# A change to a kernel

A Trainium2 kernel in raw Bass. Each change is traced through the code before it is run; then its result is given, and at the end why.

## The inputs

From the reference program:

~~~python
D_MODEL = 2048
BATCH = 1
SEQ = 512
DEPTH = 2
N_MIXERS = 2
ROPE_THETA = 500000.0
NORM_EPS = 1e-6
BLOCK = 128
POS_OFFSET_MAX = 1024
NEG_INF = -1e30
MLA_HEADS = 16
MLA_Q_RANK = 512
MLA_KV_RANK = 512
MLA_NOPE = 128
MLA_ROPE = 64
MLA_V = 128
MLA_WIDTH = MLA_HEADS * MLA_V
MLA_IN = MLA_Q_RANK + MLA_KV_RANK + MLA_ROPE + MLA_WIDTH
SWA_Q_HEADS = 32
SWA_KV_HEADS = 4
SWA_GROUP = SWA_Q_HEADS // SWA_KV_HEADS
SWA_HEAD_DIM = 64
SWA_WINDOW = 128
SWA_ROPE_DIM = SWA_HEAD_DIM // 4
SWA_WIDTH = SWA_Q_HEADS * SWA_HEAD_DIM
SWA_KV_WIDTH = SWA_KV_HEADS * SWA_HEAD_DIM
SWA_IN = SWA_WIDTH + 2 * SWA_KV_WIDTH + SWA_WIDTH
N_MLA = (DEPTH + 1) // 2
N_SWA = DEPTH // 2
DEPTH_2 = 1
CHUNK = 64
D_MIX = D_MODEL
SB_WIDTH = D_MIX // 2
LRU_WIDTH = D_MIX - SB_WIDTH
SB_HEAD_DIM = 128
SB_HEADS = SB_WIDTH // SB_HEAD_DIM
LRU_BLOCKS = 8
LRU_BLOCK_DIM = LRU_WIDTH // LRU_BLOCKS
CONV_WIDTH = 4
LRU_C = 8.0
Q_BLOCK = 128
EPS = 1e-6
D_IN = 4 * SB_WIDTH + 2 * LRU_WIDTH
def setup_inputs(seed=0):
    out = dict(first_inputs(seed))
    for name, value in second_inputs(seed + 1).items():
        if name != "x":
            out[name + "_2"] = value
    return out
def setup_inputs(seed=0):
    import zlib
    import numpy as np
    out = dict(_drawn_inputs(seed))
    spreads = {}
    factors = {'layer_norm': 3.785,
     'mla_q_norm': 8.0,
     'mla_kv_norm': 7.579,
     'swa_sinks': 6.419,
     'norm_gain_2': 5.326,
     'q_norm_gain_2': 8.0,
     'k_norm_gain_2': 8.0,
     'conv_b_2': 9.647,
     'lru_b_a_2': 64.0,
     'lru_b_x_2': 64.0}
    for name, (base, spread) in spreads.items():
        noise = np.random.default_rng([zlib.crc32(name.encode()), seed]).standard_normal(out[name].shape)
        drawn = base * np.exp(spread * noise) if base else spread * noise
        out[name] = __import__('jax').numpy.asarray(drawn.astype(out[name].dtype))
    for name, factor in factors.items():
        out[name] = (out[name] * factor).astype(out[name].dtype)
    return out
~~~

## The kernel

This version passes the check below. Parts that the changes do not touch are left out, as marked.

~~~python
from contextlib import ExitStack
import numpy as np
import concourse.bass as bass
from concourse import mybir
from concourse.alu_op_type import AluOpType as ALU
F32 = mybir.dt.float32
F32R = mybir.dt.float32r
I32 = mybir.dt.int32
ACT = mybir.ActivationFunctionType
AX = mybir.AxisListType
P = 128
S = 512
D = 2048
KC = D // P
NB = S // P
# ... lines 16 to 35 left out
GATHER = 2 * 7 * P
# ... lines 37 to 40 left out
PHASES = {"load": (1, 0, 0), "in": (1, 1, 9), "mla": (H1 + 1, H1, 2), "out1": (KC // 2 - 1, KC // 2, 2),
          "angles2": (1, 0, 0), "norm2": (1, 0, 0), "kv": (1, 1, 4), "swa": (PAIRS + 1, PAIRS, 2),
# ... lines 43 to 47 left out
    at = 0
# ... lines 49 to 62 left out
BEFORE = {1: ("mla", H1, 0), 2: ("swa", PAIRS, 1), 3: ("stick", H3, 5)}
# ... lines 64 to 68 left out
STEPS = {
    "load": {
        "A": ("hi0 hi1 hi2 hi3 hi4 hi5 hi6 hi7 hi8 hi9 hi10 hi11 hi12 hi13 hi14 hi15 sq0 sq1 sq2 sq3 sq4 sq5 sq6 "
              "sq7 sq8 sq9 sq10 sq11 sq12 sq13 sq14 sq15").split(),
        "V": ("zeros lo0 lo1 lo2 lo3 lo4 lo5 lo6 lo7 lo8 lo9 lo10 lo11 lo12 lo13 lo14 lo15 pos sum1 sum2 sum3 sum4 "
              "sum5 sum6 sum7 sum8 sum9 sum10 sum11 sum12 sum13 sum14 sum15").split(),
        "G": "zero".split(),
    },
    "in": {
        "T": "norm norms fold norm_tok".split(),
        "A": ("root hi0 sq0 hi1 sq1 hi2 sq2 table rope_sin hi3 sq3 hi4 sq4 rope_cos hi5 sq5 hi6 sq6 hi7 sq7 k_low "
              "kt_hi root_kv kr_hi root_tok").split(),
        "V": ("rstd ev0 lo0 z1 z2 ev1 lo1 a00 a01 a02 a03 a04 a05 a06 a07 r0 ev2 lo2 ev3 lo3 scaled ev4 lo4 ev5 lo5 "
              "ev6 lo6 ev7 lo7 k_sum0 k_sum1 ev8 kt_lo rkv kr_lo rstd_tok scale").split(),
        "G": "sum0 sum1 sum2 sum3 sum4 sum5 sum6 sum7".split(),
    },
    "mla": {
        "T": "s3 s2 s1 s0 t3 t2 t1 t0 values pv".split(),
        "A": "exp3 exp2 exp1 exp0 pt_hi3 pt_hi2 pt_hi1 pt_hi0 tanh turned_hi0 turned_hi1 qa_hi qb_hi v_hi0 v_hi1 v_hi2 v_hi3 kn_hi qn_hi".split(),
        "V": ("mask3 top3 minus3 mask2 top2 mask1 top1 mask0 top0 minus inv3 norm3 inv0 norm2 norm1 norm0 turned pt_lo3 "
              "pt_lo2 pt_lo1 pt_lo0 gate v_lo0 v_lo1 v_lo2 v_lo3 q_cos q_sin0 q_sin1 q_sin2 q_sin3 qr kn_ev qa_lo "
              "qb_lo kn_lo qn_lo y silu").split(),
        "G": "turned_lo0 turned_lo1".split(),
    },
    "out1": {
        "A": "sq0 sq1".split(),
        "V": "x0 x1".split(),
        "G": "sum0 sum1".split(),
    },
    "angles2": {
        "B": "cos sin".split(),
        "W": "pos sinks a00 a01 a02 a03 a04 a05 a06 a07 r0 a10 a11 a12 a13 a14 a15 a16 a17 r1".split(),
    },
    "norm2": {
        "A": "hi0 hi1 hi2 hi3 hi4 hi5 hi6 hi7 hi8 hi9 hi10 hi11 sq0 hi12 hi13 hi14 hi15 sq1".split(),
        "V": "lo0 lo1 lo2 lo3 lo4 lo5 lo6 lo7 lo8 lo9 lo10 lo11 x0 x1 lo12 lo13 lo14 lo15".split(),
        "G": "sum0 sum1".split(),
    },
    "kv": {
        "T": "norm dup0 dup1 dup2 dup3 rstd_tok v0 v1".split(),
        "A": "root dup k_hi0 k_hi1 kd_hi0 kd_hi1 kd_hi2 kd_hi3 v_hi0 v_hi1".split(),
        "V": ("rstd ev0 k_lo0 ev1 k_lo1 ev2 k_sin0 k_cos0 kr0 kd_lo0 k_sin1 k_cos1 kr1 kd_lo1 k_sin2 k_cos2 kr2 "
              "kd_lo2 k_sin3 k_cos3 kr3 kd_lo3 ev3 scale v_lo0 v_lo1").split(),
    },
    "swa": {
        "T": "s00 s01 s10 s11 pv_prev0 pv_prev1 t00 t01 t10 t11 pv0 pv1".split(),
        "A": ("exp00 exp01 exp02 exp03 sink0 exp10 exp11 exp12 exp13 sink1 norm0 norm1 tanh low_prev0 low_prev1 pt_hi00 "
              "pt_hi01 pt_hi10 pt_hi11 q_hi0 q_hi1 turned_hi y_low0 y_low1").split(),
# ... lines 117 to 123 stand in the diff
        "V": "x0 x1".split(),
        "G": "sum0 sum_f0 sum1 sum_f1".split(),
    },
    "norm3": {
        "T": "norm norm_b".split(),
        "A": ("hi0 hi1 hi2 hi3 hi4 hi5 hi6 hi7 hi8 hi9 hi10 hi11 sq0 sq_f0 hi12 hi13 hi14 hi15 sq1 sq_f1 root "
              "root_b ones abs exp").split(),
        "V": ("gains lo0 lo1 lo2 lo3 lo4 lo5 lo6 lo7 lo8 lo9 lo10 lo11 x0 x1 lo12 lo13 lo14 lo15 rstd mean_a mean_b "
              "rstd_a rstd_b rate0 rate1 rate2 rate3 rate4 rate5 rate6 rate7 rate8 rate9 rate10 rate11 rate12 "
              "rate13 rate14 rate15 rate16 rate17 rate18 rate19 rate20 rate21 rate22").split(),
        "G": "sum0 sum_f0 sum1 sum_f1".split(),
    },
    "stick": {
        "T": "z3 z2 z1 z0 t3 t2 t1 t0 lru pv q_norm k_norm vt".split(),
        "A": ("tanh_s abs3 exp3 abs2 exp2 abs1 exp1 abs0 exp0 ln3 ln2 ln1 ln0 weights3 tanh_e weights2 pt_hi3_e "
              "pt_hi2_e weights1 weights0 xc_hi w_hi pt_hi3 pt_hi2 pt_hi1 pt_hi0 tanh_l turned_hi tanh_r tanh_i q_sq q_sq_hi "
              "a tanh_a m q_root q_hi k_sq k_sq_hi k_root k_hi v_hi").split(),
        "V": ("gate silu_s sp3 seen3 after3 log_w3 masked3 sp2 seen2 after2 log_w2 masked2 sp1 seen1 after1 log_w1 "
              "masked1 sp0 seen0 after0 log_w0 masked0 pt_lo3_e pt_lo2_e xl_ev conv0 conv1 conv2 conv3 turned xc_lo w_lo "
              "pt_lo3 pt_lo2 pt_lo1 pt_lo0 silu_e gl_ev silu_l turned_lo log_a q_ev y q_sq_lo a2 m2 ix u h y_lru q_rms qn "
              "k_ev q_lo k_sq_lo v_ev k_rms kn k_lo v_lo").split(),
    },
    "out3": {
        "V": "old0 x0 old1 x1".split(),
    },
}
ENGINES = "TAVGBW"
class Steps:
    def __init__(self, table):
        self.table = table
        self.base = {}
        total = {e: 0 for e in ENGINES}
        for phase, (bodies, _, _) in PHASES.items():
            for e in ENGINES:
                self.base[phase, e] = total[e]
                total[e] += bodies * len(table.get(phase, {}).get(e, []))
    def value(self, phase, step, body):
        engine, name = step.split(".")
        names = self.table[phase][engine]
        return self.base[phase, engine] + body * len(names) + names.index(name) + 1
class Program:
    def __init__(self, eng, me, sems, steps):
        self.eng, self.me, self.sems, self.steps = eng, me, sems, steps
        self.names, self.count, self.skipped, self.name = [], 0, 0, None
    def body(self, phase, i):
# ... lines 169 to 171 left out
        assert isinstance(i, int) or not self.skipped or not self.names, (phase, self.me)
    def at(self, step, body=None, phase=None):
        return (self.sems[step[0]],
                self.steps.value(phase or self.name, step, self.i if body is None else body))
# ... lines 176 to 182 left out
def lin(const, per, i):
    return const + i * per if per and not (isinstance(i, int) and i == 0) else const
def first_pieces(phases):
    at, found = 0, []
# ... lines 187 to 192 left out
class Tile:
    def __init__(self, phase, i, k=0, odd=None):
        at = 0
# ... lines 196 to 199 left out
        self.phase, self.i, self.k = phase, i, k
        self.per, self.at = PHASES[phase][2], at + k
# ... lines 202 to 204 left out
        self.static_first = self.per == 0 or isinstance(i, int) and i == 0
        self.odd = i % 2 == 1 if isinstance(i, int) else odd
# ... lines 207 to 211 left out
    def order(self, p):
        if self.phase in OUTPUTS and not (isinstance(self.i, int) and self.i == 0) or self.at < 2:
# ... lines 214 to 219 left out
    def piece_slot(self, p):
        n = self.base() + self.order(p) + (0 if self.phase in OUTPUTS and isinstance(self.i, int) and self.i == 0
# ... lines 222 to 233 left out
    def raw_free(self):
        natural = 2 * PIECES - 1 if self.at == 2 else PIECES * (self.at - 1)
        if self.phase in OUTPUTS and isinstance(self.i, int) and self.i == 1:
            return self.base() + PIECES * (self.k + 1)
        if self.phase in OUTPUTS and not (isinstance(self.i, int) and self.i == 0):
            return lin(self.base() + 2 * PIECES - 1 + self.k - SPLIT, PIECES * self.per, self.i)
        if self.phase in ("kv", "stick") and self.k == 0 and (self.per == 0 or isinstance(self.i, int) and self.i == 0):
# ... lines 241 to 280 left out
def build(nc, x, positions, sinks, params, consts, w, out):
# ... lines 282 to 285 left out
    with ExitStack() as ctx:
        def sb(name, shape, dt=F32, scope=ctx):
            return scope.enter_context(nc.sbuf_tensor(name, shape, dt))
        turned, gathered = sb("turned", [P, GATHER]), sb("gathered", [P, GATHER])
# ... lines 290 to 335 left out
        with ExitStack() as scope:
# ... lines 337 to 340 left out
            pair = sb("pair", [P, NB, 2, HD2], F32R, scope)
# ... lines 342 to 346 left out
            s_pT_hi, s_pT_lo = sb("s_pT_hi", [P, 2 * 7 * P], F32R, scope), sb("s_pT_lo", [P, 2 * 7 * P], F32R, scope)
# ... lines 348 to 415 left out
        def weight_dmas(tile):
# ... lines 417 to 430 left out
            name, col = {
# ... lines 432 to 435 left out
                "swa": ("swa_w_in", (i * P if k == 0 else C_GATE2 + i * P)),
# ... lines 437 to 463 left out
        def split(buf, tile, p):
            n = 2 * V1 if tile.phase == "mla" and tile.k == 1 and tile.odd and p in VALUES else P
            return buf[:, tile.piece_slot(p), :].rearrange("p (c n) -> p c n", n=n)
# ... lines 467 to 496 left out
        def multiply(q, tile, p, psum, a_hi, a_lo, chunk, start, stop, before=lambda chunk: None,
                     chunks=range(PIECE // P), counted=1):
# ... lines 499 to 509 left out
        def multiply_tile(q, tile, psum, before=lambda chunk: None):
# ... lines 511 to 514 left out
        def copy_hi(q, out, in_, step, scale=1.0, rest=False):
            q.eng.activation(out, in_, ACT.Copy if isinstance(scale, float) else ACT.Identity,
                             scale=scale).then_inc(*q.did(step, rest))
        def sub_lo(q, out, in_, hi_part, step):
            q.eng.tensor_tensor(out, in_, hi_part.bitcast(F32), ALU.subtract).then_inc(*q.did(step))
# ... lines 520 to 523 left out
        def loop(eng, a, b, step=1):
# ... lines 525 to 534 left out
        def sync_program(eng):
            q = Program(eng, "S", sems, steps)
# ... lines 537 to 547 left out
            for k in range(2, 9):
                load_tile(eng, Tile("in", 0, k))
            attention_dmas(q, "mla", 1)
            output_dmas(q, 1, "kv")
            q.body("norm2", 0)
            spill(q, 1)
            for k in range(2, 4):
                load_tile(eng, Tile("kv", 0, k))
            eng.wait_ge(s_spill, 64)
            q.eng.wait_ge(*q.at(f"A.hi{KC - 1}"))
            q.eng.wait_ge(*q.at(f"V.lo{KC - 1}"))
            eng.dma_start(s_con[:, :], consts[:, NCON:NCON + NSCON]).then_inc(s_scon, 16)
            attention_dmas(q, "swa", 2)
            output_dmas(q, 2, "stick")
            q.body("norm3", 0)
            spill(q, 2)
            eng.wait_ge(s_spill, 128)
            q.eng.wait_ge(*q.at(f"A.hi{KC - 1}"))
            q.eng.wait_ge(*q.at(f"V.lo{KC - 1}"))
            eng.dma_start(d_con[:, :], consts[:, CONST["strict"].start:CONST["strict01"].stop]).then_inc(s_dcon, 16)
            stick_dmas(q)
            output_dmas(q, 3, None)
        def spill(q, n):
            for part in range(4):
                if part == 3:
                    q.eng.wait_ge(*q.at("V.x1", phase=f"norm{n + 1}", body=0))
                else:
                    q.eng.wait_ge(*q.at("V.x1", phase=f"out{n}", body=2 * part + 1))
                q.eng.dma_start(x_dram[4 * part:4 * part + 4].rearrange("c p s -> p c s"),
                                xT[:, 4 * part:4 * part + 4, :]).then_inc(s_spill, 16)
        def store_y(q, phase, body, tile_at):
            q.eng.wait_ge(*q.at("V.y" if phase == "mla" else "V.y_prev", body=body, phase=phase))
            q.eng.dma_start(y_dram[tile_at], (y_out if phase == "mla" else s_y)[:, 0, :]).then_inc(s_ystore, 16)
        def load_y(q, n, part):
            attention, units, last = BEFORE[n]
            stores = sum(BEFORE[m][1] - 1 for m in range(1, n)) + (4 * part + 4 if n < 3 and part < 3 else units - 1)
            q.eng.wait_ge(s_ystore, 16 + 16 * stores)
            q.eng.wait_ge(s_used, Tile(attention, units - 1, last).used(part))
            chunks = slice(4 * part, min(4 * part + 4, KC - 2 if n == 2 else KC - 1))
            q.eng.dma_start(y_whole[:, chunks, :], y_dram[chunks].rearrange("c p s -> p c s")).then_inc(s_yload[part], 16)
        def attention_dmas(q, phase, n):
            units, tiles = PHASES[phase][1:]
            def gather(i):
                q.eng.wait_ge(*q.at("V.turned", body=i, phase=phase))
                if phase == "mla":
                    gather_dmas(q, SLOTS, SYNC_BANDS)
                else:
                    gather_dmas(q, PAIR_SLOTS, range(QUADS))
            def unit(i, store, odd=None, turned=True):
                for k in range(tiles):
                    load_tile(q.eng, Tile(phase, i, k, odd))
                    if k == 0 and turned:
                        gather(i - 1)
                if store:
                    store_y(q, phase, i - 1, i - (2 if phase == "mla" else 3))
            unit(0, False, turned=False)
            unit(1, False, turned=False)
            if phase == "mla":
                with loop(q.eng, 2, units - 1, 2) as i:
                    unit(i, True, False)
                    unit(i + 1, True, True)
            else:
                unit(2, False)
                with loop(q.eng, 3, units) as i:
                    unit(i, True)
            load_tile(q.eng, Tile(f"out{n}", 0, 0))
            gather(units - 1)
            if phase == "mla":
                load_tile(q.eng, Tile(f"out{n}", 0, 1))
                for part in range(3):
                    load_y(q, n, part)
                store_y(q, phase, units - 1, units - 2)
            else:
                store_y(q, phase, units - 1, units - 3)
                q.eng.sem_inc(s_ystore, 16)
                load_y(q, n, 2)
            if n == 1:
                q.eng.wait_ge(*q.at("V.qn_lo", body=units - 1, phase=phase))
                q.eng.dma_start(s_pos_i, positions.to_broadcast([P, S])).then_inc(s_pos, 16)
                q.eng.wait_ge(*q.at("T.s0", body=units, phase=phase))
                q.eng.dma_start(s_sinks[:, 0, :], sinks.to_broadcast([P, H2])).then_inc(s_pos, 16)
        def stick_dmas(q):
            units = PHASES["stick"][1]
            def lru_weights(i):
                if not (isinstance(i, int) and i == 0):
                    q.eng.wait_ge(*q.at("V.w_lo", body=i - 1, phase="stick"))
                for n, name in enumerate(("lru_w_a_2", "lru_w_x_2")):
                    q.eng.dma_start(d_w[:, n, :], w[name][bass.ds(i, 1)].rearrange("o i j -> (o i) j")).then_inc(s_lru, 16)
            def store(i, attention, lru):
                if attention:
                    q.eng.wait_ge(*q.at("V.y", body=i, phase="stick"))
                    q.eng.dma_start(y_dram[i - 1 + H3], d_y[:, 0, :]).then_inc(s_ystore, 16)
                if lru:
                    q.eng.wait_ge(*q.at("V.y_lru", body=i, phase="stick"))
                    q.eng.dma_start(y_dram[i], d_y[:, 1, :]).then_inc(s_ylru, 16)
            def unit(i, attention, lru):
                first = isinstance(i, int) and i == 0
# ... lines 645 to 666 left out
        def output_dmas(q, n, after):
# ... lines 668 to 679 left out
            def unit(i):
                for k in range(2):
                    load_tile(q.eng, Tile(phase, i, k))
                if isinstance(i, int) and i == 2:
# ... lines 684 to 702 left out
        def load_A(q):
# ... lines 704 to 710 left out
            q.eng.wait_ge(*q.at("G.zero"))
# ... lines 712 to 786 left out
        def sum_G(q, j, first, into, source):
            q.eng.wait_ge(*q.at(source))
            s = square[:, j % 2, :]
            if not first:
                q.eng.wait_ge(*q.at(f"G.sum{j - 1}"))
# ... lines 792 to 797 left out
        def in_T(q):
# ... lines 799 to 825 left out
            q.eng.wait_ge(*q.at(f"G.sum{KROPE - 1}"))
# ... lines 827 to 838 left out
        def in_A(q):
# ... lines 840 to 843 left out
            for k in range(KROPE + 1):
# ... lines 845 to 855 left out
                if k < KROPE:
                    copy_hi(q, c_hi[:, k, :], c_raw[:, k % 2, :], f"hi{k}", g("gq", k) if k < RC else g("gkv", k - RC))
                    if k >= 2:
                        q.eng.wait_ge(*q.at(f"G.sum{k - 2}"))
# ... lines 860 to 877 left out
        def in_V(q):
# ... lines 879 to 918 left out
            sub_lo(q, kt_lo[:, :], k_sum[:, :], kt_hi[:, :], "kt_lo")
# ... lines 920 to 924 left out
            sub_lo(q, kr_lo[:, :], pt[1][:, :], kr_hi[:, :], "kr_lo")
# ... lines 926 to 929 left out
        def in_G(q):
            q.body("in", 0)
            q.eng.wait_ge(*q.at("T.norm"))
            for k in range(KROPE):
                into = acc_q[:, :] if k < RC else acc_kv
                if k == RC:
                    q.eng.wait_ge(*q.at(f"G.sum{k - 1}"))
# ... lines 937 to 957 left out
        def gather_dmas(q, run, bands):
            for half in range(2):
                for a in (2 * half, 2 * half + 1):
                    for k in bands:
                        q.eng.dma_start(gathered[k * Q32:(k + 1) * Q32, a * run:(a + 1) * run],
# ... lines 963 to 976 left out
        def mla_T(q, i, proj, attn, odd):
# ... lines 978 to 998 left out
            if isinstance(i, int) and i == 1:
# ... lines 1000 to 1004 left out
            if attn:
# ... lines 1006 to 1016 left out
                if not (isinstance(i, int) and i == 1):
# ... lines 1018 to 1053 left out
            if attn:
                if odd:
                    q.eng.wait_ge(*q.at("V.v_lo3"))
                q.eng.wait_ge(*q.at("G.turned_lo1" if proj else "V.pt_lo0"))
                if not isinstance(i, int) or i >= 2:
# ... lines 1059 to 1074 left out
        def mla_A(q, i, proj, attn, nxt, odd):
# ... lines 1076 to 1100 left out
            def turned_hi(b):
# ... lines 1102 to 1105 left out
            turned_hi(3)
# ... lines 1107 to 1112 left out
            turned_hi(2)
            turned_hi(1)
            turned_hi(0)
# ... lines 1116 to 1121 left out
            if proj and attn:
                for half in range(2):
                    q.eng.wait_ge(s_turned[half], lin(0, 8 * QUADS * QUADS, i))
                    copy_hi(q, half_of(pT_hi, half), half_of(gathered, half), f"turned_hi{half}")
# ... lines 1126 to 1142 left out
        def mla_G(q, i, proj, attn, odd):
            q.body("mla", i)
            if proj and attn:
                for half in range(2):
                    q.eng.wait_ge(*q.at(f"A.turned_hi{half}"))
                    sub_lo(q, half_of(pT_lo, half), half_of(gathered, half), half_of(pT_hi, half), f"turned_lo{half}")
        def mla_V(q, i, proj, attn, nxt, odd):
# ... lines 1150 to 1189 left out
            def turned_lo(b):
                if not proj:
                    q.eng.wait_ge(*q.at(f"A.pt_hi{b if b > 1 else 0}"))
                    sub_lo(q, query_block(pT_lo, b), PT_BANK[b][:, 0:(b + 1) * P].rearrange("p (j n) -> p j n", n=P),
# ... lines 1194 to 1224 left out
            if proj:
# ... lines 1226 to 1229 left out
                if not odd:
                    q.eng.wait_ge(*q.at("A.qa_hi"))
                    sub_lo(q, q_stack_a[ROPE1:P, :], qr[0:ROPE1, :], q_stack_a[0:ROPE1, :], "qa_lo")
                    q.eng.wait_ge(*q.at("A.qb_hi"))
                    sub_lo(q, q_stack_b[0:ROPE1, :], qr[ROPE1:P, :], q_stack_b[ROPE1:P, :], "qb_lo")
                q.eng.wait_ge(*q.at("A.kn_hi"))
                sub_lo(q, kn_lo[:, :], kn, kn_hi[:, :], "kn_lo")
                q.eng.wait_ge(*q.at("A.qn_hi"))
                sub_lo(q, qn_lo[:, :], (pp[0] if odd else ps[1])[:, :], qn_hi[:, :], "qn_lo")
            if attn:
                q.eng.wait_ge(*q.at("T.pv"))
                if proj and (not isinstance(i, int) or i >= 2):
# ... lines 1242 to 1251 left out
        def pipelined(q, body, phase, after, lookahead=True):
# ... lines 1253 to 1281 left out
        def y_hi(q, n, chunks):
            for j in chunks:
# ... lines 1284 to 1286 left out
                elif n == 2 and j == KC - 2:
                    q.eng.wait_ge(*q.at("V.y_prev", phase="swa", body=PAIRS))
# ... lines 1289 to 1320 left out
        def output_bank(i, k):
            return ps[2 * k] if isinstance(i, int) and i == 1 else pp[k]
        def by_turns(q, phase, i, before, a=0):
            for m in range(a, 2 * PIECES):
                p, k = divmod(m, 2)
                if p == 0 and not (isinstance(i, int) and i == 1):
# ... lines 1327 to 1343 left out
        def x_new(i):
            return d_y if isinstance(i, int) and i == 1 else square
        def output_A(q, n):
            phase, units = f"out{n}", PHASES[f"out{n}"][1]
            def unit(i):
                q.body(phase, i)
                for m in range(1 if n == LAYERS and isinstance(i, int) and i == 0 else 0, 2 * PIECES):
# ... lines 1351 to 1364 left out
        def squares_A(q, n, i, k):
            last = not isinstance(i, int) or i < LAST
            src = xT[:, bass.ds(i * 2 + k, 1), :].rearrange("p o s -> p (o s)")
            q.eng.wait_ge(*q.at(f"V.x{k}"))
            if not (isinstance(i, int) and i == 0):
                step = f"G.sum{'_f' * (n == 2)}{k}"
# ... lines 1371 to 1375 left out
        def output_V(q, n):
            phase, units = f"out{n}", PHASES[f"out{n}"][1]
            def unit(i):
                q.body(phase, i)
                first, last = (isinstance(i, int) and i == m for m in (0, units - 1))
# ... lines 1381 to 1404 left out
        def x_V(q, n, i, k):
            if isinstance(i, int) and i == 0 and k == 0:
# ... lines 1407 to 1413 left out
            if n == LAYERS and not (isinstance(i, int) and i < 2):
# ... lines 1415 to 1425 left out
        def squares_G(q, n, i):
            last = not isinstance(i, int) or i < LAST
            for k in range(2):
                for f, into, src in (("", acc[:, :], square), ("_f", acc_b, square_f))[:n]:
                    q.eng.wait_ge(*q.at(f"A.sq{f}{k}"))
                    if isinstance(i, int) and i == 0 and k == 0:
                        q.eng.tensor_copy(into, src[:, k, :]).then_inc(*q.did(f"sum{f}0"))
                    else:
                        if k:
                            q.eng.wait_ge(*q.at(f"G.sum{f}0"))
                        else:
                            q.eng.wait_ge(*(q.at(f"G.sum{f}1", i - 1) if last else q.at(f"G.sum{f}1", LAST - 1, f"out{n}")))
# ... lines 1438 to 1490 left out
        def kv_T(q):
            q.body("kv", 0)
            q.eng.wait_ge(*q.at("V.x0", phase="norm2", body=0))
            for p in range(PIECES):
                multiply(q, Tile("kv", 0, 0), p, pp[0], act_hi, act_lo, 4 * p, p == 0, p == PIECES - 1,
                         lambda ch: q.eng.wait_ge(*q.at(f"V.lo{ch}", phase="norm2", body=0)))
                if p == 1:
                    q.eng.wait_ge(*q.at("G.sum1", phase="norm2", body=0))
# ... lines 1499 to 1503 left out
            for n, (t_, v) in enumerate(DUP):
# ... lines 1505 to 1507 left out
                for m, psum in enumerate(pt):
                    d = s_dup[:, (2 * m + v) * P:(2 * m + v + 1) * P]
                    q.eng.matmul(psum[:, :], d, s_q_a[:, :] if t_ == 0 else s_pT_hi[:, 0:S], start=True, stop=False)
                    last = q.eng.matmul(psum[:, :], d, s_q_b[:, :] if t_ == 0 else s_pT_lo[:, 0:S], start=False, stop=True)
# ... lines 1512 to 1519 left out
            for t_ in range(2):
                if t_ == 1:
                    for p in range(2):
                        multiply(q, Tile("swa", 0, 0), p, pp[0], act_hi, act_lo, 4 * p, p == 0, False)
# ... lines 1524 to 1528 left out
        def kv_A(q):
# ... lines 1530 to 1543 left out
            copy_hi(q, s_pT_hi[:, 0:S], s_prob[:, 0, 0:S], "k_hi1")
# ... lines 1545 to 1547 left out
            for p in range(PIECES):
                hi(q, Tile("swa", 0, 0), p)
# ... lines 1550 to 1552 left out
        def kv_V(q):
# ... lines 1554 to 1564 left out
            sub_lo(q, s_q_b[:, :], s_q[:, :], s_q_a[:, :], "k_lo0")
# ... lines 1566 to 1568 left out
            sub_lo(q, s_pT_lo[:, 0:S], s_prob[:, 0, 0:S], s_pT_hi[:, 0:S], "k_lo1")
# ... lines 1570 to 1574 left out
            for n in range(4):
# ... lines 1576 to 1587 left out
                sub_lo(q, s_k_lo[:, n, :], dst, s_k_hi[:, n, :], f"kd_lo{n}")
            for p in range(PIECES):
                lo(q, Tile("swa", 0, 0), p)
# ... lines 1591 to 1595 left out
            for t_ in range(2):
                q.eng.wait_ge(*q.at(f"A.v_hi{t_}"))
                cols = slice(t_ * P, (t_ + 1) * P)
                sub_lo(q, s_v_lo[:, :, cols], ps[t_][:, :].rearrange("p (b n) -> p b n", n=P), s_v_hi[:, :, cols], f"v_lo{t_}")
# ... lines 1600 to 1605 left out
        def turn_pair(q, h):
            rows = turned[:, :].rearrange("p (g n) -> p g n", g=QUADS)
            for block, slot, n in ((0, 0, 1), (2, 1, 6)):
                at = (7 * h + slot) * Q32
                out_ = rows[:, :, at:at + n * Q32].rearrange("p g (b n) -> p b g n", n=Q32)
                in_ = s_prob[:, h, block * P:(block + n) * P].rearrange("p (b g n) -> p b g n", g=QUADS, n=Q32)
                m = q.eng.transpose(out_, in_)
            return m
        def pair_slots(pT, at, n):
            return pT[:, :].rearrange("p (a h n) -> p a h n", a=QUADS, h=2)[:, :, :, at * Q32:(at + n) * Q32]
        def pair_tokens(bank, to, n):
            return bank.rearrange("p (a h n) -> p a h n", a=QUADS, h=2)[:, :, :, to * Q32:(to + n) * Q32]
        def head_tokens(bank, h):
            return bank.rearrange("p (a h b n) -> p h b a n", a=QUADS, h=2, b=2)[:, h]
        def turned_blocks(pT, h, half):
            return pT[:, (7 * h + 4 * half) * P:(7 * h + (4, 7)[half]) * P]
        PARTNER = [n + ROPE2 // 2 if n < ROPE2 // 2 else n - ROPE2 // 2 if n < ROPE2 else n for n in range(32)]
        def swa_T(q, i, proj, attn):
            q.body("swa", i)
            q_tile, gate_tile = Tile("swa", i, 0), Tile("swa", i, 1)
            def piece(tile, p, psum):
                if proj:
                    multiply(q, tile, p, psum, act_hi, act_lo, 4 * p, p == 0, p == PIECES - 1)
            def scores(h, half):
                if attn:
                    for b in (2 * half, 2 * half + 1):
                        t_, k_ = slice(b * P, (b + 1) * P), max(b - 1, 0) * P
                        o = BANKS[h][half][:, b % 2 * 2 * P:(b % 2 + 1) * 2 * P]
                        q.eng.matmul(o, (s_q_a, s_q_b)[h][:, t_], pairk_hi[:, k_:k_ + 2 * P], start=True, stop=False)
                        m = q.eng.matmul(o, (s_q_a, s_q_b)[h][:, t_], pairk_lo[:, k_:k_ + 2 * P], start=False, stop=True)
                    m.then_inc(*q.did(f"s{h}{half}", rest=h == 1 and half == 1 and isinstance(i, int) and i == 1))
            def turn(h):
                if not proj:
                    if h == 0:
                        q.eng.wait_ge(*q.at("V.y_prev"))
                    q.eng.wait_ge(*q.at(f"A.norm{h}"))
                    for slot, b, k_ in ((0, 0, 0), (1, 1, 0), (2, 1, 1), (3, 2, 1)):
                        n = (b * 2 + (k_ - max(b - 1, 0))) * P
                        m = q.eng.transpose(TURNED[h][0][:, slot * P:(slot + 1) * P], s_prob[:, h, n:n + P], c("ident"))
                    m.then_inc(*q.did(f"t{h}0"))
                    for slot, b, k_ in ((1, 3, 3), (2, 2, 2), (3, 3, 2)):
                        n = (b * 2 + (k_ - (b - 1))) * P
                        m = q.eng.transpose(TURNED[h][1][:, slot * P:(slot + 1) * P], s_prob[:, h, n:n + P], c("ident"))
                    m.then_inc(*q.did(f"t{h}1"))
# ... lines 1650 to 1656 stand in the diff
                    for n, (j, at, to, blocks) in enumerate(parts):
                        both = pair[:, j, :, :].rearrange("p d n -> p (d n)")
                        q.eng.matmul(pair_tokens(bank[:, :], to, blocks), both, pair_slots(s_pT_hi, at, blocks),
                                     start=n == 0, stop=False, skip_group_check=True)
                        m = q.eng.matmul(pair_tokens(bank[0:HD2, :], to, blocks), pair[:, j, 0, :], pair_slots(s_pT_lo, at, blocks),
                                         start=False, stop=n == len(parts) - 1, skip_group_check=True)
                    m.then_inc(*q.did(f"pv_prev{half}", rest=half == 1 and proj))
            def pv():
                if not proj:
                    q.eng.wait_ge(*q.at("V.pt_lo11"))
                    q.eng.wait_ge(*q.at("G.pair", i))
                    hi_, lo_ = (pT[:, :].rearrange("p (h n) -> p h n", h=2) for pT in (s_pT_hi, s_pT_lo))
                    for half, parts in enumerate((((0, 0, 0, 2), (1, 2, 1, 1)), ((2, 5, 0, 2), (1, 3, 0, 1), (3, 4, 1, 1)))):
                        bank = SUM_BANK[half][:, :].rearrange("p (h n) -> p h n", h=2)
                        for n, (j, at, to, blocks) in enumerate(parts):
                            from_, t_ = slice(at * P, (at + blocks) * P), slice(to * P, (to + blocks) * P)
                            both = pair[:, j, :, :].rearrange("p d n -> p (d n)")
                            q.eng.matmul(bank[:, :, t_], both, hi_[:, :, from_], start=n == 0, stop=False, skip_group_check=True)
                            m = q.eng.matmul(bank[0:HD2, :, t_], pair[:, j, 0, :], lo_[:, :, from_], start=False,
                                             stop=n == len(parts) - 1, skip_group_check=True)
                        m.then_inc(*q.did(f"pv{half}", rest=half == 1 and not proj))
            if attn:
                q.eng.wait_ge(*q.at("V.q_lo1", i - 1))
                q.eng.wait_ge(*q.at("G.keys", i - 1))
            scores(0, 0)
            scores(0, 1)
            scores(1, 0)
            scores(1, 1)
            if attn:
                piece(q_tile, 0, pp[0])
                piece(q_tile, 1, pp[0])
            piece(q_tile, 2, pp[0])
            if not proj:
                early_output(q, 2, 0, 1)
                q.eng.wait_ge(*q.at("V.gate"))
                early_output(q, 2, 1, 3)
            piece(q_tile, 3, pp[0])
            pv_prev()
            if not proj:
                early_output(q, 2, 3, 4)
                early_output(q, 2, 4, 5, range(0, 2))
            turn(0)
            if not proj:
                early_output(q, 2, 4, 5, range(2, 4))
# ... lines 1701 to 1717 left out
        def swa_A(q, i, proj, attn, nxt):
            q.body("swa", i)
            ends = nxt and nxt.phase == "out2"
            def this_hi(p):
                if proj:
                    hi(q, Tile("swa", i, 1), p)
# ... lines 1724 to 1734 left out
            def sink(h):
                if attn:
                    q.eng.activation(s_sinkexp[:, h, :], s_minus[:, h, :], ACT.Exp, bias=s_sink[:, 0, h:h + 1]).then_inc(*q.did(f"sink{h}"))
# ... lines 1738 to 1748 left out
            def low_prev(half):
                if attn and (not isinstance(i, int) or i >= 2):
                    q.eng.wait_ge(*q.at(f"T.pv_prev{half}"))
                    q.eng.activation(s_y_low[0:HD2, half, :], PAIR_BANK[half][HD2:P, :], ACT.Copy).then_inc(*q.did(f"low_prev{half}"))
            def gathered_hi():
                if attn and proj:
                    for half in range(2):
                        q.eng.wait_ge(s_turned[half], lin(8 * QUADS * QUADS * (H1 - 1), 8 * QUADS * QUADS, i))
                    copy_hi(q, s_pT_hi[:, :], gathered[:, :], "turned_hi", rest=True)
            def turned_hi(h, half):
                if not proj:
                    q.eng.wait_ge(*q.at(f"T.t{h}{half}"))
                    copy_hi(q, turned_blocks(s_pT_hi, h, half), TURNED[h][half][:, half * P:], f"pt_hi{h}{half}")
            weights(0, 0)
            weights(0, 1)
            sink(0)
# ... lines 1765 to 1768 left out
            sink(1)
# ... lines 1770 to 1786 left out
            turned_hi(0, 0)
            turned_hi(0, 1)
            turned_hi(1, 0)
            turned_hi(1, 1)
# ... lines 1791 to 1812 left out
        def swa_V(q, i, proj, attn, nxt):
            q.body("swa", i)
            q_tile, gate_tile = Tile("swa", i, 0), Tile("swa", i, 1)
# ... lines 1816 to 1821 left out
            def maxima(h, half):
                if attn:
                    if half == 0:
                        q.eng.wait_ge(*q.at(f"T.s{h}1"))
                        if h == 0:
                            q.eng.wait_ge(*q.at("G.sink", i))
                        q.eng.wait_ge(*q.at(("V.gate", "V.minus01")[h]))
                        q.eng.sem_inc(*q.did(f"ready{h}"))
                    for b in (2 * half, 2 * half + 1):
                        scores = BANKS[h][half][:, b % 2 * 2 * P:(b % 2 + 1) * 2 * P]
                        m = q.eng.tensor_tensor_reduce(scores, scores, sc("band")[:, b * 2 * P - half * 2 * P:(b + 1) * 2 * P - half * 2 * P],
                                                       s_q_scale[:, b:b + 1], s_sink[:, 1, h:h + 1], ALU.add, ALU.min,
                                                       s_minus[:, h, b:b + 1])
                    m.then_inc(*q.did(f"minus{h}{half}"))
            def inverse(h):
                if attn:
                    q.eng.wait_ge(*q.at(f"A.sink{h}"))
                    q.eng.tensor_tensor(s_total[:, h, :], s_total[:, h, :], s_sinkexp[:, h, :], ALU.add).then_inc(*q.did(f"sum{h}"))
                    q.eng.wait_ge(*q.at(f"V.sum{h}"))
                    q.eng.reciprocal(s_inv[:, h, :], s_total[:, h, :]).then_inc(*q.did(f"inv{h}"))
            def turned_lo(h, half):
                if not proj:
                    q.eng.wait_ge(*q.at(f"A.pt_hi{h}{half}"))
                    sub_lo(q, turned_blocks(s_pT_lo, h, half), TURNED[h][half][:, half * P:], turned_blocks(s_pT_hi, h, half),
                           f"pt_lo{h}{half}")
            def first_lo(p):
                if not proj:
                    lo(q, Tile("out2", 0, 1), p)
            if not proj:
                y_lo(q, 2, range(0, 2))
            if attn:
                multiplied(q, Tile("swa", i - 1, 1))
                if not isinstance(i, int) or i >= 2:
                    q.eng.wait_ge(*q.at("V.silu", i - 1))
                q.eng.tensor_tensor(s_gate, pp[1][:, :], rstd[:, :], ALU.mult).then_inc(*q.did("gate"))
            if not proj:
                y_lo(q, 2, range(2, 4))
            first_lo(0)
            def sum_prev(half):
                q.eng.wait_ge(*q.at(f"A.low_prev{half}"))
                for h in range(2):
                    to = s_y_sum[h * HD2:(h + 1) * HD2, half * 2 * P:(half + 1) * 2 * P]
                    q.eng.tensor_tensor(to.rearrange("p (b a n) -> p b a n", b=2, a=QUADS), head_tokens(PAIR_BANK[half][0:HD2, :], h),
                                        head_tokens(s_y_low[0:HD2, half, :], h), ALU.add).then_inc(*q.did(f"sum_prev{half}{h}"))
            prev = attn and (not isinstance(i, int) or i >= 2)
            maxima(0, 0)
            maxima(0, 1)
# ... lines 1869 to 1875 stand in the diff
            first_lo(1)
            if not proj:
                y_lo(q, 2, range(8, 12))
            first_lo(2)
            if attn and proj:
                for h in range(2):
                    q.eng.wait_ge(*q.at(f"A.norm{h}"))
                    m = turn_pair(q, h)
                    if h == 0:
                        this_lo(0)
                m.then_inc(*q.did("turned"))
            else:
                this_lo(0)
            this_lo(1)
            if proj:
                multiplied(q, q_tile)
                if attn:
                    q.eng.wait_ge(*q.at("V.q_lo1", i - 1))
                q.eng.tensor_tensor(s_q[:, :], pp[0][:, :], s_cos[:, :], ALU.mult).then_inc(*q.did("q_cos"))
                q.eng.stream_shuffle(s_spin, pp[0][:, :], PARTNER).then_inc(*q.did("q_turn"))
                q.eng.wait_ge(*q.at("V.q_turn"))
                q.eng.tensor_tensor(s_spin, s_spin, s_sin[:, :], ALU.mult).then_inc(*q.did("q_sin"))
                q.eng.wait_ge(*q.at("V.q_sin"))
                q.eng.tensor_tensor(s_q[:, :], s_q[:, :], s_spin, ALU.add).then_inc(*q.did("qr"))
            this_lo(2)
            if proj:
                q.eng.wait_ge(*q.at("A.q_hi0"))
                sub_lo(q, s_q_a[HD2:P, :], s_q[0:HD2, :], s_q_a[0:HD2, :], "q_lo0")
                q.eng.wait_ge(*q.at("A.q_hi1"))
                q.eng.tensor_tensor(s_q_b[0:HD2, :], s_q[HD2:P, :], s_q_b[HD2:P, :].bitcast(F32),
                                    ALU.subtract).then_inc(*q.did("q_lo1", rest=not attn))
            this_lo(3)
            if prev:
                sum_prev(0)
                sum_prev(1)
                if proj:
                    q.eng.wait_ge(s_ystore, lin(16 * (H1 - 2), 16, i))
                q.eng.wait_ge(*q.at("V.sum_prev11"))
                q.eng.scalar_tensor_tensor(s_y[:, 0, :] if proj else y_whole[:, KC - 2, :], s_y_sum[:, :], 0.5, s_y[:, 1, :],
                                           ALU.mult, ALU.mult).then_inc(*q.did("y_prev"))
                q.eng.wait_ge(*q.at("V.y_prev"))
            if attn:
                q.eng.wait_ge(*q.at("A.tanh"))
                q.eng.scalar_tensor_tensor(s_y[:, 1, :], s_th[:, :], 1.0, s_gate, ALU.add,
                                           ALU.mult).then_inc(*q.did("silu", rest=proj))
            if not proj:
                y_lo(q, 2, range(12, KC - 1))
            turned_lo(0, 0)
            turned_lo(0, 1)
            first_lo(3)
            turned_lo(1, 0)
            turned_lo(1, 1)
            def sum_rows(half):
                if not proj:
                    q.eng.wait_ge(*q.at(f"A.y_low{half}"))
                    for h in range(2):
                        from_ = slice(h * 2 * P, (h + 1) * 2 * P)
                        q.eng.tensor_tensor(s_y_sum[h * HD2:(h + 1) * HD2, half * 2 * P:(half + 1) * 2 * P],
                                            SUM_BANK[half][0:HD2, from_], s_y_low[0:HD2, half, from_],
                                            ALU.add).then_inc(*q.did(f"y_sum{half}{h}"))
            sum_rows(0)
            sum_rows(1)
            if not proj:
                q.eng.wait_ge(*q.at("V.y_sum11"))
                q.eng.scalar_tensor_tensor(last_y, s_y_sum[:, :], 0.5, s_y[:, 1, :], ALU.mult, ALU.mult).then_inc(*q.did("y"))
            next_lo(0)
            next_lo(1)
            next_lo(2)
            next_lo(3)
        def swa_G(q, i, proj, attn):
            q.body("swa", i)
            prev = attn and not (isinstance(i, int) and i == 1)
            if attn:
# ... lines 1949 to 1954 stand in the diff
                else:
                    q.eng.wait_ge(*q.at("V.v_lo1", phase="kv", body=0))
                for dst, src in ((pairk_hi, s_k_hi), (pairk_lo, s_k_lo)):
                    m = q.eng.tensor_copy(dst[:, :], src[:, bass.ds(i // PAIRS_PER_KV, 1), :].bitcast(F32).rearrange("p o s -> p (o s)"))
                m.then_inc(*q.did("keys"))
            if not proj:
                y_lo(q, 2, Y_GPSIMD[2])
            if attn:
                if prev:
                    q.eng.wait_ge(*q.at("T.pv_prev1"))
                for place, src in ((0, s_v_hi), (1, s_v_lo)):
                    m = q.eng.tensor_copy(pair[:, :, place, :], src[:, :, bass.ds((i - 1) // PAIRS_PER_KV * HD2, HD2)].bitcast(F32))
                m.then_inc(*q.did("pair"))
        def norm3_T(q):
            q.body("norm3", 0)
            last_unit_T(q, 2)
            for p in range(PIECES):
                multiply(q, Tile("stick", 0, XL), p, ps[2], act_hi, act_lo, 4 * p, p == 0, p == PIECES - 1,
                         lambda ch: q.eng.wait_ge(*q.at(f"V.lo{ch}")))
                if p == 2:
                    q.eng.wait_ge(*q.at("G.sum_f1"))
                    q.eng.matmul(ps[0][:, :], c("ones"), acc[:, :], start=True, stop=True).then_inc(*q.did("norm"))
                    q.eng.matmul(ps[1][:, :], c("ones"), acc_b, start=True, stop=True).then_inc(*q.did("norm_b"))
            q.eng.wait_ge(*q.at("V.x1"))
            multiply_tile(q, Tile("stick", 0, GL), pp[1])
        def norm3_A(q):
            q.body("norm3", 0)
            q.eng.wait_ge(*q.at("V.gains"))
            last_unit_A(q, 2, Tile("stick", 0, XL))
            for p in range(PIECES):
                hi(q, Tile("stick", 0, GL), p)
            rms_A(q, ps[0], D, "T.norm", "root", root[:, :])
            for p in range(PIECES):
                hi(q, Tile("stick", 0, Q3), p)
            q.eng.wait_ge(*q.at("V.mean_b"))
            q.eng.activation(root[:, :], rstd[:, :], ACT.Sqrt, bias=c("eps", 0), scale=1.0 / D).then_inc(*q.did("root_b"))
            copy_hi(q, d_ones[:, :], c("ones"), "ones")
            lam = par[:, PARAM["lam"]]
            q.eng.activation(d_t[:, :], lam, ACT.Abs).then_inc(*q.did("abs"))
            q.eng.wait_ge(*q.at("A.abs"))
            q.eng.activation(d_t[:, :], d_t[:, :], ACT.Exp, scale=-1.0).then_inc(*q.did("exp"))
        def norm3_V(q):
            q.body("norm3", 0)
            q.eng.tensor_tensor(gains[:, :], par[:, PARAM["gf"]], par[:, PARAM["g3"]], ALU.mult).then_inc(*q.did("gains"))
# ... lines 1999 to 2047 left out
        def stick_T(q, i, proj, attn):
# ... lines 2049 to 2104 left out
            if attn:
                q.eng.wait_ge(*q.at("V.turned_lo" if proj else "V.pt_lo0"))
                if not isinstance(i, int) or i >= 2:
# ... lines 2108 to 2143 left out
        def stick_A(q, i, proj, attn, nxt):
# ... lines 2145 to 2150 left out
            def turned_hi(b, step=None):
# ... lines 2152 to 2193 left out
            if attn:
# ... lines 2195 to 2197 left out
                else:
                    for b in reversed(range(NB)):
# ... lines 2200 to 2204 left out
                        if b == 2:
                            turned_hi(3, "pt_hi3_e")
                            turned_hi(2, "pt_hi2_e")
# ... lines 2208 to 2217 left out
            turned_hi(1)
            turned_hi(0)
# ... lines 2220 to 2223 left out
            if proj:
                q.eng.wait_ge(*q.at("V.gl_ev"))
                q.eng.activation(d_thl[:, :], d_gl[:, :], ACT.Tanh, scale=0.5).then_inc(*q.did("tanh_l"))
                if attn:
                    for half in range(2):
                        q.eng.wait_ge(s_turned[half], lin(8 * QUADS * QUADS * (H1 + PAIRS - 2), 8 * QUADS * QUADS, i))
                    copy_hi(q, d_pT_hi[:, 0:QUADS * SLOTS], gathered[:, 0:QUADS * SLOTS], "turned_hi", scale=0.5)
# ... lines 2231 to 2269 left out
        def stick_V(q, i, proj, attn, nxt):
# ... lines 2271 to 2278 left out
            def turned_lo(b):
                if not proj:
                    moved = "_e" if b > 1 and not proj else ""
                    q.eng.wait_ge(*q.at(f"A.pt_hi{b if b > 1 else 0}{moved}"))
                    sub_lo(q, query_block(d_pT_lo, b), turned_bank(b, proj)[:, 0:(b + 1) * P].rearrange("p (j n) -> p j n", n=P),
                           query_block(d_pT_hi, b), f"pt_lo{b}{moved}")
            def silu_s(step, tanh):
                q.eng.wait_ge(*q.at(tanh))
                if not isinstance(i, int) or i >= 2:
# ... lines 2288 to 2298 left out
            if attn:
# ... lines 2300 to 2302 left out
                if isinstance(i, int) and i == 1:
# ... lines 2304 to 2350 left out
            if proj:
                q.eng.wait_ge(*q.at("A.xc_hi"))
                sub_lo(q, d_xc_lo[:, :], d_xc[:, :], d_xc_hi[:, :], "xc_lo")
                q.eng.wait_ge(*q.at("A.w_hi"))
                sub_lo(q, d_w_lo[:, :, :], d_w[:, :, :], d_w_hi[:, :, :], "w_lo")
# ... lines 2356 to 2371 left out
            if proj and attn:
                q.eng.wait_ge(*q.at("A.turned_hi"))
                all_ = slice(0, QUADS * SLOTS)
                q.eng.scalar_tensor_tensor(d_pT_lo[:, all_], gathered[:, all_], 0.5, d_pT_hi[:, all_].bitcast(F32),
# ... lines 2376 to 2393 left out
            if proj:
                q.eng.wait_ge(*q.at("A.q_sq_hi"))
                sub_lo(q, d_q_lo[:, :], d_sq, d_q_hi[:, :], "q_sq_lo")
# ... lines 2397 to 2414 left out
            if proj:
# ... lines 2416 to 2423 left out
                sub_lo(q, d_q_lo[:, :], d_q[:, :], d_q_hi[:, :], "q_lo")
            lo_(GS, 0, 1)
            if proj:
                q.eng.wait_ge(*q.at("A.k_sq_hi"))
                sub_lo(q, d_k_lo[:, :], d_sq, d_k_hi[:, :], "k_sq_lo")
# ... lines 2429 to 2433 left out
            if proj:
# ... lines 2435 to 2439 left out
                sub_lo(q, d_k_lo[:, :], d_k[:, :], d_k_hi[:, :], "k_lo")
                q.eng.wait_ge(*q.at("A.v_hi"))
                sub_lo(q, d_v_lo[:, :], pt[0][:, :], d_v_hi[:, :], "v_lo")
# ... lines 2443 to 2447 left out
        def _(eng):
# ... lines 2449 to 2454 left out
            pipelined(q, swa_T, "swa", None, lookahead=False)
# ... lines 2456 to 2460 left out
        def _(eng):
            q = Program(eng, "A", sems, steps)
# ... lines 2463 to 2469 left out
            pipelined(q, swa_A, "swa", Tile("out2", 0, 0))
# ... lines 2471 to 2477 left out
        def _(eng):
            q = Program(eng, "V", sems, steps)
# ... lines 2480 to 2486 left out
            pipelined(q, swa_V, "swa", Tile("out2", 0, 0))
# ... lines 2488 to 2494 left out
        def _(eng):
            q = Program(eng, "G", sems, steps)
# ... lines 2497 to 2541 left out
~~~

## The check

Each version is built for the chip and then run in the instruction-level simulator with its race detector on. The run must end, and the outputs must be finite and agree with the reference within bounds. A version can fail by a data race, a semaphore race, a deadlock, NaN or inf, wrong values, a read of memory that it has not written, or a refusal by the build. The simulator fills memory that was never written with NaN and refuses most reads of bytes that still belong to an earlier tile.

## Change 1, to the kernel above

~~~diff
--- before.py
+++ after.py
@@ -117,7 +117,7 @@
         "V": ("gate ready0 minus00 minus01 ready1 minus10 minus11 sum0 inv0 lo_prev sum1 inv1 turned q_cos q_turn q_sin qr "
               "q_lo0 q_lo1 sum_prev00 sum_prev01 sum_prev10 sum_prev11 y_prev silu pt_lo00 pt_lo01 pt_lo10 pt_lo11 "
               "y_sum00 y_sum01 y_sum10 y_sum11 y").split(),
-        "G": "sink keys pair".split(),
+        "G": "sink low_parts keys pair".split(),
     },
     "out2": {
         "A": "sq0 sq_f0 sq1 sq_f1".split(),
@@ -1650,7 +1650,7 @@
             def pv_prev():
                 if not attn or (isinstance(i, int) and i == 1):
                     return
-                q.eng.wait_ge(*q.at("V.lo_prev"))
+                q.eng.wait_ge(*q.at("G.low_parts" if proj else "V.lo_prev"))
                 q.eng.wait_ge(*q.at("G.pair", i - 1))
                 for half, parts in enumerate((((0, 0, 0, 2), (1, 2, 1, 1)), ((2, 4, 0, 2), (1, 3, 0, 1), (3, 6, 1, 1)))):
                     bank = PAIR_BANK[half]
@@ -1869,7 +1869,7 @@
             maxima(1, 0)
             maxima(1, 1)
             inverse(0)
-            if prev:
+            if not proj:
                 q.eng.wait_ge(*q.at("A.turned_hi", i - 1))
                 sub_lo(q, s_pT_lo[:, :], gathered[:, :], s_pT_hi[:, :], "lo_prev")
             inverse(1)
@@ -1949,6 +1949,9 @@
                 if prev:
                     q.eng.wait_ge(*q.at("A.sink1", i - 1))
                 q.eng.tensor_copy(s_sink[:, :, :], s_sinks[:, :, bass.ds((i - 1) * 2, 2)]).then_inc(*q.did("sink"))
+            if prev and proj:
+                q.eng.wait_ge(*q.at("A.turned_hi", i - 1))
+                sub_lo(q, s_pT_lo[:, :], gathered[:, :], s_pT_hi[:, :], "low_parts")
             if proj:
                 if attn:
                     q.eng.wait_ge(*q.at("T.s11"))
~~~

### Trace

1. The hunks, in order.
 - STEPS: the "swa" G list gains `low_parts` between `sink` and `keys`. G goes from 3 to 4 counts per body.
 - `pv_prev` (T): the wait becomes `G.low_parts` when `proj`, and stays `V.lo_prev` otherwise.
 - `swa_V`: the subtraction `gathered - s_pT_hi -> s_pT_lo`, with its wait on `A.turned_hi` of i-1, now runs only when `not proj`.
 - `swa_G`: the same subtraction and wait run when `prev and proj`, as `low_parts`, after `sink` and before `keys`. It touches SBUF only: `s_pT_lo`, `gathered`, `s_pT_hi`.

2. Is the operand legal on GpSimd? `s_pT_lo` and `s_pT_hi` are `[P, 2 * 7 * P]` F32R and `gathered` is `[P, GATHER]` = 1792 columns, all in SBUF. `mla_G` already runs `sub_lo` from `gathered`. No PSUM operand appears, so this closes.

3. Do the counts hold? `Steps.value` works from the table, so named waits move along with it. In body 1 `low_parts` is skipped, as it is in bodies 0 and PAIRS; V already skipped `lo_prev` in body 1, and G already skipped `sink` in body 0. In a middle V body `lo_prev` is skipped ahead of `sum1`. The body of `did` is left out; `rest` and the `skipped` field show that skipped steps are accounted for. Nothing printed waits on `V.lo_prev` in a middle body any more.

4. Can G hang? In body 2 G issues `sink`, then waits for `A.turned_hi` of body 1. That needs `s_turned`, which needs `V.turned` of body 1. V's maxima in body 1 need `G.sink` of body 1, already issued. In body i V waits directly on G only for `G.sink` of i, which precedes `low_parts`. T's `pv_prev` needs `low_parts` of i, whose inputs belong to body i-1. There is no cycle.

5. Is the write of `s_pT_lo` ordered after T's earlier read? In body 3, `low_parts` waits for `A.turned_hi` of body 2, which A issues after `low_prev1`; that waited for `T.pv_prev1` of body 2. G's own `pair` also waited for `T.pv_prev1`. In body PAIRS, V's write waits for `A.turned_hi` of PAIRS-1, behind the same chain. Ordered.

6. Is `s_pT_hi` safe under G's read? A overwrites it in `gathered_hi` of body i, after `low_prev` waited for `T.pv_prev1` of i, and T waited for `G.low_parts` of i. Ordered.

7. What keeps `gathered` intact while G reads it? Its writer is the sync queue: `gather(i)` does `q.eng.wait_ge(*q.at("V.turned", body=i, phase=phase))` and then `gather_dmas` writes `gathered`. Previously V issued `lo_prev` before `turned`, with both counted on V's semaphore, so waiting for `V.turned` of i covered the read of `gathered`. Now the read sits on G.

8. Does `V.turned` of i imply `G.low_parts` of i by another path? For i = 5, V's printed waits before `turned` are: `T.s01` and `T.s11`, issued before `pv_prev`; `G.sink`, issued before `low_parts`; V's own steps; `A.sink0`, `A.sink1`; and `A.norm0`, `A.norm1`. In A's list `norm0 norm1` come before `tanh low_prev0 low_prev1`, so `norm` does not carry A's wait on `pv_prev`. T's scores wait for `G.keys` of i-1 = 4, which precedes `low_parts` of 5. `this_lo(0)` concerns the gate tile of unit 5, which T multiplies only in later work. Nothing here reaches `low_parts` of 5.

9. Does the sync queue itself add an order? Before `gather(5)`, `unit(6, True)` issues `load_tile` of tile (6, 0). By `raw_free`, `PIECES * (self.at - 1)` covers the tile two back, (5, 0), split by the `next_lo` calls of body 4. `store_y` follows the gather. The rest of `gather_dmas` is partly left out; its callers pass no phase or body number, so a per-unit wait there is not evident. The path stays open.

10. How wide is the window? By the Trainium skill's GPSIMD page, a two-input elementwise op costs about 2.6 cycles per element at 1.2 GHz, so 1792 columns take near 3.9 us. Meanwhile V's maxima, A's exps and norms, and the turn proceed from `G.sink` alone. The overlap may be rare in time, but it is unordered by any semaphore.

11. Ranking: the certain fault is the unordered pair of G's read of `gathered` in body i and the sync queue's gather DMA write for i, from body 2 on. Stale weights would follow only on some schedules. Forecast: the race detector reports a data race on `gathered`.

Verdict before the run: it fails with a data race (chance of passing: 9 in 100).

### Result

The version failed with a data race.

~~~text
RaceCondition: Single-core race (core 0)
WRITE(gathered) without proper synchronization with prior op READ(gathered) which is Pool instruction #77, but this WRITE is only synchronized with Pool instructions through #76. The current op is SDMA packets on HWDGE queue of SP (qSPDynamicHW) engines 0,1,2,3,4,5,6,7,8,9,10,11,12,13,14,15 (#278 on engine 0).
Prior Instruction I-10543 :  PL TensorTensor wait:S[scalar_steps]>=R[Pool_tmp_10540] out=[dt.float32r@s_pT_lo_set:[[1792, 128], [1, 1792]]] in=[dt.float32@gathered_set:[[1792, 128], [1, 1792]], dt.float32@s_pT_hi_set:[[1792, 128], [1, 1792]]] op=AluOpType.subtract  update:S[gpsimd_steps]++1
Current Instruction I-356 :  SP DMACopy wait:S[vector_steps]>=R[SP_tmp_353] out=[dt.float32@gathered_set:[[1792, 32], [1, 448]]] in=[dt.float32@turned_set:[[1792, 32], [1, 448]]] queue=qSPDynamicHW mode=Copy oob_is_err=True cce_op=AluOpType.bypass single_packet=False ant_dge_precooked=False  update:S[gathered_half0]+=16
~~~

## Trying a fix

Steps 7 to 9 found it: I-356, SP's DMA write of `gathered`, waits only on `vector_steps` and covers Pool through #76, while `low_parts`, I-10543, is Pool #77. `gather` must also wait for `G.low_parts` of its body, except body 1, where it is skipped.

~~~diff
--- before.py
+++ after.py
@@ -590,4 +590,6 @@
             def gather(i):
                 q.eng.wait_ge(*q.at("V.turned", body=i, phase=phase))
+                if phase == "swa" and not (isinstance(i, int) and i == 1):
+                    q.eng.wait_ge(*q.at("G.low_parts", body=i, phase=phase))
                 if phase == "mla":
                     gather_dmas(q, SLOTS, SYNC_BANDS)
~~~

Each swa gather from body 2 to PAIRS-1 now follows GpSimd's read of the same body. `low_parts` of i needs only `A.turned_hi` of i-1 and earlier steps, so no cycle arises. V lost its direct wait before rewriting `turned`, but `A.norm0` of i follows `A.turned_hi` of i-1 on A and keeps that order. A left-out line that relied on `V.lo_prev` is the remaining risk, and it looks small. Chance of passing: 87 in 100.

The patched version passed the check.

The run confirms that ordering the sync queue behind `G.low_parts` removes the race, and that no deadlock or wrong value shows in the simulator; the patched version was not run on a chip. The patch cures the fault and keeps the subtraction on G. It gives up the overlap of the gather, and of the sync queue's later loads and stores, with that read. The printed code shows no other place to mend; for the left-out lines that the try names as a risk, only the clean run speaks.

## Why change 1 failed

A wait on one engine's step count, where a compute instruction raised it, covers that engine's own earlier compute reads, and those of another engine only where the first engine had itself waited for them, directly or through a chain of waits. In the passing kernel `lo_prev` stood ahead of `turned` on V's one semaphore, so the wait on `V.turned` also protected the read of `gathered`.

A chip would be exposed too: the Trainium skill's overview says engines synchronize only through semaphores and calls unsynced access a real hazard. A late subtract would take the next pair's weights against the old `s_pT_hi`. Whether timing lets that happen is not run.

The trace in hindsight. The forecast of the change was right, and by the true cause. Steps 7 and 8 decided it. The window of step 10 recounts: 1792 × 2.6 / 1.2 is about 3883 ns. The word "stale" in step 11 is loose: the DMA overwrites what G has yet to read, so a late subtract would find weights that are too new, not too old.

Steps 3, 8 and 9 leaned partly on left-out lines, among them the body of `did`, the waits around `norm`, the body of `multiplied`, whose call for the gate tile of i-1 step 8 leaves out of its list, and the rest of `gather_dmas`. The failing run settles step 9's open path: no order with the Pool read came from there. The patched version's clean run agrees with steps 4, 5 and 6, in the simulator.

To carry over. When a read moves to another engine, find every later writer of the buffer that was ordered behind the read by the old engine's step count, here the sync queue's gather DMA, and check that it is now ordered behind the new reader, by a wait on that engine's semaphore or through a chain of other waits.
